# A change to a kernel

A Trainium2 kernel in Tile for eight cores. Each change is traced through the code before it is run; then its result is given, and at the end why.

## The inputs

From the reference program:

~~~python
D_MODEL = 1024
BATCH = 1
SEQ = 512
DEPTH = 2
D_MIX = 1024
MLA_HEADS = 8
QK_NOPE = 64
QK_ROPE = 32
QK_HEAD = QK_NOPE + QK_ROPE
V_HEAD = 64
Q_LORA = 384
KV_LORA = 256
MLA_WIDTH = MLA_HEADS * V_HEAD
ROPE_THETA = 10000.0
Q_BLOCK = 128
POOL_WINDOWS = (2, 4, 8, 16)
POOL_GROUPS = len(POOL_WINDOWS)
POOL_WIDTH = D_MIX - MLA_WIDTH
POOL_GROUP_DIM = POOL_WIDTH // POOL_GROUPS
D_IN = Q_LORA + KV_LORA + QK_ROPE + POOL_WIDTH
D_FF = 2816
EPS = 1e-6
kernel_name = "hybrid_mla_pool_macaron_encoder"
_drawn_inputs = setup_float32
def setup_float32(seed: int = 0) -> dict:
    key = jax.random.key(0)
    ks = jax.random.split(key, 20)
    f32 = jnp.float32
    def w(k, shape, fan_in):
        return jax.random.normal(k, shape, f32) * (fan_in ** -0.5)
    def gain(k, shape):
        return 1.0 + 0.02 * jax.random.normal(k, shape, f32)
    return {
        "x": jax.random.normal(ks[0], (BATCH, SEQ, D_MODEL), f32),
        "ffn1_norm": gain(ks[1], (DEPTH, D_MODEL)),
        "ffn1_w_gu": w(ks[2], (DEPTH, D_MODEL, 2 * D_FF), D_MODEL),
        "ffn1_w_down": w(ks[3], (DEPTH, D_FF, D_MODEL), D_FF),
        "mix_norm": gain(ks[4], (DEPTH, D_MODEL)),
        "w_in": w(ks[5], (DEPTH, D_MODEL, D_IN), D_MODEL),
        "q_lat_norm": gain(ks[6], (DEPTH, Q_LORA)),
        "kv_lat_norm": gain(ks[7], (DEPTH, KV_LORA)),
        "w_uq": w(ks[8], (DEPTH, Q_LORA, MLA_HEADS * QK_HEAD), Q_LORA),
        "w_uk": w(ks[9], (DEPTH, KV_LORA, MLA_HEADS * QK_NOPE), KV_LORA),
        "w_uv": w(ks[10], (DEPTH, KV_LORA, MLA_HEADS * V_HEAD), KV_LORA),
        "q_norm": gain(ks[11], (DEPTH, QK_HEAD)),
        "k_norm": gain(ks[12], (DEPTH, QK_HEAD)),
        "w_pool": w(ks[13], (DEPTH, POOL_GROUPS, POOL_GROUP_DIM, POOL_GROUP_DIM), POOL_GROUP_DIM),
        "pool_scale": gain(ks[14], (DEPTH, POOL_WIDTH)),
        "w_out": w(ks[15], (DEPTH, D_MIX, D_MODEL), D_MIX),
        "ffn2_norm": gain(ks[16], (DEPTH, D_MODEL)),
        "ffn2_w_gu": w(ks[17], (DEPTH, D_MODEL, 2 * D_FF), D_MODEL),
        "ffn2_w_down": w(ks[18], (DEPTH, D_FF, D_MODEL), D_FF),
    }
def setup_float32(seed=0):
    import zlib
    import numpy as np
    out = dict(_drawn_inputs(seed))
    spreads = {}
    factors = {'ffn1_norm': 4.879,
     'mix_norm': 3.926,
     'q_lat_norm': 8.0,
     'kv_lat_norm': 8.0,
     'q_norm': 8.0,
     'k_norm': 8.0,
     'pool_scale': 4.023,
     'ffn2_norm': 6.246}
    for name, (base, spread) in spreads.items():
        noise = np.random.default_rng([zlib.crc32(name.encode()), seed]).standard_normal(out[name].shape)
        drawn = base * np.exp(spread * noise) if base else spread * noise
        out[name] = __import__('jax').numpy.asarray(drawn.astype(out[name].dtype))
    for name, factor in factors.items():
        out[name] = (out[name] * factor).astype(out[name].dtype)
    return out
def setup_inputs():
    return {k: jnp.asarray(v).astype(jnp.bfloat16) for k, v in setup_float32(0).items()}
~~~

## The kernel

This version passes the check below.

~~~python
import numpy as np
import ml_dtypes
import concourse.bass as bass
from concourse import mybir
ALL = ("core_a", "core_b", "hbm")
BF = mybir.dt.bfloat16
F32 = mybir.dt.float32
F16 = mybir.dt.float16
I32 = mybir.dt.int32
ACT = mybir.ActivationFunctionType
ALU = mybir.AluOpType
AX = mybir.AxisListType
GROUPS = [list(range(8))]
EPS = 1e-6
HID = 352
LAT = {"P": 0.2, "V": 0.13, "S": 0.2, "G": 0.4}
def input_shard_spec():
    return {
        "ffn1_w_down": (None, ALL, None),
        "ffn2_w_down": (None, ALL, None),
        "w_uq": (None, None, ALL),
        "w_uk": (None, None, ALL),
        "w_uv": (None, None, ALL),
        "w_pool": (None, ("core_a", "core_b"), None, "hbm"),
        "pool_scale": (None, ALL),
    }
def _rope_table():
    pos = np.arange(512, dtype=np.float32)
    inv = (10000.0 ** (-np.arange(0, 32, 2, dtype=np.float32) / 32)).astype(np.float32)
    ang = pos[:, None] * inv[None, :]
    c, s = np.cos(ang), np.sin(ang)
    tab = np.concatenate([c, c, -s, s], axis=1).astype(np.float32)
    return np.ascontiguousarray(tab.reshape(4, 128, 64).transpose(1, 0, 2))
def _band_table():
    out = np.zeros((8, 128, 5, 128), np.float32)
    for core in range(8):
        w = (2, 4, 8, 16)[core // 2]
        left, right = w // 2, w - 1 - w // 2
        full = np.zeros((512, 512), np.float32)
        for i in range(512):
            lo, hi = max(i - left, 0), min(i + right + 1, 512)
            full[lo:hi, i] = 1.0 / (hi - lo)
            full[i, i] -= 1.0
        blk = lambda a, b: full[a * 128 : a * 128 + 128, b * 128 : b * 128 + 128]
        out[core] = np.stack([blk(0, 0), blk(1, 1), blk(3, 3), blk(1, 0), blk(0, 1)], axis=1)
    return out.astype(ml_dtypes.bfloat16)
class Ev:
    def __init__(self):
        self.t = None
class Sched:
    def __init__(self):
        self.free = {"P": 0.0, "V": 0.0, "S": 0.0, "G": 0.0}
        self.threads = []
        self.n = 0
        self.prio = 0
    def spawn(self, gen, t, prio=None):
        ev = Ev()
        prio = self.prio if prio is None else prio
        self.n += 1
        self._next({"gen": gen, "prio": prio, "n": self.n, "ev": ev}, t, None)
        return ev
    def _next(self, th, t, eng):
        self.now = t + LAT.get(eng, 0.0)
        caller, self.prio = self.prio, th["prio"]
        now = self.now
        try:
            th["req"] = th["gen"].send(eng)
        except StopIteration:
            th["ev"].t = now
            return
        finally:
            self.prio, self.now = caller, now
        if isinstance(th["req"], tuple):
            th["req"], th["sp"] = {th["req"][0]: th["req"][1]}, th["req"][2] if len(th["req"]) > 2 else 0
        else:
            th["sp"] = th["req"].pop(None, 0) if isinstance(th["req"], dict) else 0
        same = eng == "P" and isinstance(th["req"], dict) and "P" in th["req"]
        th["t"] = t if same else self.now
        self.threads.append(th)
    def run(self):
        while self.threads:
            best = None
            for th in self.threads:
                r = th["req"]
                if isinstance(r, Ev):
                    if r.t is None:
                        continue
                    key = (max(th["t"], r.t), -1, 0, th["n"])
                    eng = None
                elif isinstance(r, float):
                    key, eng = (th["t"] + r, -1, 0, th["n"]), None
                else:
                    eng = min(r, key=lambda e: max(th["t"], self.free[e]) + r[e])
                    key = (max(th["t"], self.free[eng]), th["sp"], th["prio"], th["n"])
                if best is None or key < best[0]:
                    best = (key, th, eng)
            key, th, eng = best
            self.threads.remove(th)
            if eng is None:
                self._next(th, key[0], None)
            else:
                end = key[0] + th["req"][eng]
                self.free[eng] = end
                self._next(th, end, eng)
def kernel(tc, ins, outs):
    nc = tc.nc
    v, s, pe, sp = nc.vector, nc.scalar, nc.tensor, nc.sync
    out = outs[0]
    ident_d = nc.inline_tensor(np.eye(128).astype(ml_dtypes.bfloat16), name="ident_tab")
    rope_d = nc.inline_tensor(_rope_table(), name="rope_tab")
    band_d = nc.inline_tensor(_band_table(), name="band_tab")
    sc = Sched()
    with (
        tc.sbuf_pool(name="const", bufs=1) as cp,
        tc.sbuf_pool(name="wts", bufs=1) as wp,
        tc.sbuf_pool(name="act", bufs=2) as ap,
        tc.sbuf_pool(name="st", bufs=2) as stp,
        tc.psum_pool(name="ps", bufs=1) as pp,
    ):
        def bank(tag, dtype=F32, shape=None):
            return pp.tile(shape or [128, 512], dtype, tag=tag, bufs=1, name="bk" + tag)
        ident = cp.tile([128, 128], BF, name="ident")
        s.dma_start(out=ident[:], in_=ident_d[:, :])
        xrow = [ap.tile([128, 1024], BF, tag=f"fin{j}", bufs=1, name=f"xrow{j}") for j in range(4)]
        sp.dma_start(out=xrow[0][:], in_=ins["x"][0, 0:128, :])
        gsrc = cp.tile([48, 128], BF, name="gsrc")
        for n, key in enumerate(("ffn1_norm", "mix_norm", "ffn2_norm")):
            s.dma_start(
                out=gsrc[n * 16 : n * 16 + 16, :], in_=ins[key][:, :].rearrange("l (c d) -> (l c) d", c=8)
            )
        pid = nc.sync.partition_id()
        x0 = cp.tile([128, 4, 128], BF, name="x0")
        id16 = cp.tile([128, 128], F16, name="id16")
        id8 = cp.tile([128, 128], F16, name="id8")
        sel = cp.tile([128, 64], F16, name="sel")
        ones = cp.tile([128, 128], BF, name="ones")
        lones = cp.tile([128, 2], BF, name="lones")
        warm = cp.tile([128, 128], BF, name="warm")
        epsb = cp.tile([128, 1], F32, name="epsb")
        tabd = cp.tile([128, 2], F32, name="tabd")
        epsc = cp.tile([128, 2], F32, name="epsc")
        gains = cp.tile([128, 3, 2, 8], F32, name="gains")
        wgu = [wp.tile([128, 8, 2, 384], BF, name=f"wgu{i}") for i in range(3)]
        wdn = [wp.tile([128, 3, 1024], BF, name=f"wdn{i}") for i in range(3)]
        for w in wgu:
            nc.gpsimd.memset(w[:, :, :, HID:384], 0.0)
        def gu_dmas(f):
            l, key = f // 2, ("ffn1", "ffn2")[f % 2]
            o = []
            src = ins[key + "_w_gu"][l].rearrange("(c p) n -> p c n", p=128)
            for cc in range(4):
                for h in range(2):
                    o.append(
                        lambda cc=cc, h=h: sp.dma_start(
                            out=wgu[f % 3][:, cc * 2 : cc * 2 + 2, h, 0:HID],
                            in_=src[:, cc * 2 : cc * 2 + 2, bass.ds(pid * HID + h * 2816, HID)],
                        )
                    )
            return o
        def dn_dmas(f):
            l, key = f // 2, ("ffn1", "ffn2")[f % 2]
            dsrc = ins[key + "_w_down"][l]
            return [
                lambda t=t, k=k: sp.dma_start(out=wdn[f % 3][0:k, t, :], in_=dsrc[t * 128 : t * 128 + k, :])
                for t, k in ((0, 128), (1, 128), (2, 96))
            ]
        rope = cp.tile([128, 4, 64], F32, name="rope")
        band = cp.tile([128, 5, 128], BF, name="band")
        mixw = [{}, {}]
        win = wp.tile([128, 8, 1184], BF, name="win")
        def mix_dmas(l):
            m, o = mixw[l], []
            def tile(key, shape):
                m[key] = wp.tile(shape, BF, name=f"{key}_{l}")
                return m[key]
            def dma(dst, src, at=None):
                o.append((dst[0:1] if at is None else at, lambda: sp.dma_start(out=dst, in_=src)))
            wic = ins["w_in"][l].rearrange("(c p) n -> p c n", p=128)
            m["win"] = win
            uq, ukv = tile("uqb", [128, 3, 96]), tile("ukvb", [128, 2, 128])
            latg, qk = tile("latg", [128, 5]), tile("qkb", [128, 2, 96])
            pool, psb, wo = tile("pool", [128, 64]), tile("psb", [128, 1]), tile("out", [128, 1024])
            for c in range(8):
                dma(win[:, c, :], wic[:, c, :], win[0:1, c, 0:1])
            tp = lambda key: ins[key][l].rearrange("(t p) -> p t", p=128)
            wr = lambda key: ins[key][l].rearrange("(t p) n -> p t n", p=128)
            dma(uq[:], wr("w_uq"), uq[0:1, 0, 0:1])
            dma(ukv[:, :, 0:64], wr("w_uk"), ukv[0:1, 0, 0:1])
            dma(ukv[:, :, 64:128], wr("w_uv"), ukv[0:1, 0, 64:65])
            dma(latg[:, 0:3], tp("q_lat_norm"), latg[0:1, 0:1])
            dma(latg[:, 3:5], tp("kv_lat_norm"), latg[0:1, 3:4])
            dma(psb[64:128, :], ins["pool_scale"][l].unsqueeze(1), psb[64:65, :])
            dma(qk[:, 0, :], ins["q_norm"][l].partition_broadcast(128), qk[0:1, 0, 0:1])
            dma(qk[:, 1, :], ins["k_norm"][l].partition_broadcast(128), qk[0:1, 1, 0:1])
            if l == 0:
                dma(rope[:], rope_d[:, :, :], rope[0:1, 0, 0:1])
            if l == 0:
                dma(band[:], band_d[bass.ds(pid, 1), :, :, :].rearrange("o p b f -> (o p) b f"), band[0:1, 0, 0:1])
            dma(pool[:], ins["w_pool"][l, 0], pool[0:1, 0:1])
            dma(wo[0:64, :], ins["w_out"][l, bass.ds(pid * 64, 64), :], wo[0:1, 0:1])
            dma(wo[64:128, :], ins["w_out"][l, bass.ds(pid * 64 + 512, 64), :], wo[64:65, 0:1])
            big = [x for x in o if x[0].tensor.name == win.tensor.name]
            small = [x for x in o if x[0].tensor.name != win.tensor.name]
            n = len(big)
            return [[b] + small[i * len(small) // n : (i + 1) * len(small) // n] for i, b in enumerate(big)]
        def gate(*tiles):
            yield ("G", 0.1)
            for t in tiles:
                nc.gpsimd.memset(t, 0.0)
        def first_loads():
            for d in gu_dmas(0):
                d()
            sp.dma_start(out=xrow[1][:], in_=ins["x"][0, 128:256, :])
            for d in dn_dmas(0):
                d()
            for j in range(2, 4):
                sp.dma_start(out=xrow[j][:], in_=ins["x"][0, j * 128 : j * 128 + 128, :])
            for j in range(4):
                sp.dma_start(
                    out=x0[:, j, :],
                    in_=ins["x"][0, bass.ds(pid * 16 + 128 * j, 16), :].rearrange("r (c d) -> (r c) d", c=8),
                )
        first_loads()
        def loader():
            for t0, dt, groups in load_plan:
                if t0 > sc.now:
                    yield float(t0 - sc.now)
                for grp in groups:
                    if isinstance(grp, tuple):
                        grp[1].t = sc.now
                        continue
                    if isinstance(grp, Ev):
                        yield grp
                        continue
                    yield from gate(*[g[0] for g in grp])
                    for g in grp:
                        g[1]()
                    yield float(dt)
        def pairs(items, n):
            return [items[i : i + n] for i in range(0, len(items), n)]
        gud = lambda f: [(wgu[f % 3][0:1, cc * 2, h, 0:1], d) for (cc, h), d in zip(
            [(cc, h) for cc in range(4) for h in range(2)], gu_dmas(f))]
        dnd = lambda f: [(wdn[f % 3][0:1, t, 0:1], d) for t, d in enumerate(dn_dmas(f))]
        ffn0_done = Ev()
        pgo = [Ev(), Ev()]
        load_plan = [
            (8.0, 1.5, mix_dmas(0) + [("set", pgo[0])]),
            (26.0, 3.0, pairs(gud(1) + dnd(1), 2)),
            (48.0, 3.0, [ffn0_done] + pairs(gud(2) + dnd(2), 2)),
            (68.0, 2.5, mix_dmas(1) + [("set", pgo[1])]),
            (85.0, 4.0, pairs(gud(3) + dnd(3), 2)),
        ]
        def prep_mix(l):
            m = mixw[l]
            E = lambda dv, ds: {"V": dv, "S": ds}
            def ev(e, dst, src, scale=None):
                if e == "S":
                    s.activation(dst, src, ACT.Copy, scale=1.0 if scale is None else scale)
                elif scale is None:
                    v.tensor_copy(dst, src)
                else:
                    v.tensor_scalar(dst, src, scale, None, ALU.mult)
            lg = wp.tile([128, 5], F32, name=f"latgf{l}")
            ev((yield E(0.07, 0.2)), lg[:], m["latg"][:])
            m["uq"] = wp.tile([128, 3, 128], F16, name=f"wuq{l}")
            m["ukv"] = wp.tile([128, 2, 128], F16, name=f"wukv{l}")
            for t in range(3):
                ev((yield E(0.15, 0.2)), m["uq"][:, t, 0:96], m["uqb"][:, t, :], lg[:, t : t + 1])
            for t in range(2):
                ev((yield E(0.15, 0.2)), m["ukv"][:, t, :], m["ukvb"][:, t, :], lg[:, 3 + t : 4 + t])
            ev((yield E(0.1, 0.2)), m["uq"][:, :, 96:112], m["uq"][:, :, 80:96])
            ev((yield E(0.1, 0.2)), m["uq"][:, :, 112:128], m["uq"][:, :, 64:80])
            m["ps"] = wp.tile([128, 1], F32, name=f"pscale{l}")
            ev((yield E(0.07, 0.2)), m["ps"][64:128, :], m["psb"][64:128, :])
            g = wp.tile([128, 2, 96], F32, name=f"qkg{l}")
            ev((yield E(0.15, 0.2)), g[:, 0, :], m["qkb"][:, 0, :], 1.0 / 16)
            ev((yield E(0.15, 0.2)), g[:, 1, :], m["qkb"][:, 1, :], float(np.sqrt(96.0)))
            tab = wp.tile([128, 4, 256], F32, name=f"qktab{l}")
            for i, o_pe, o_n in ((0, 64, 0), (1, 128, 192)):
                bc = lambda a, b: g[:, i, a:b].unsqueeze(1).to_broadcast([128, 4, b - a])
                yield ("V", 0.35)
                v.tensor_copy(tab[:, :, o_n : o_n + 64], bc(0, 64))
                yield ("V", 0.25)
                v.tensor_tensor(tab[:, :, o_pe : o_pe + 32], rope[:, :, 0:32], bc(64, 96), ALU.mult)
                yield ("V", 0.15)
                v.tensor_tensor(tab[:, :, o_pe + 32 : o_pe + 48], rope[:, :, 32:48], bc(80, 96), ALU.mult)
                yield ("V", 0.15)
                v.tensor_tensor(tab[:, :, o_pe + 48 : o_pe + 64], rope[:, :, 48:64], bc(64, 80), ALU.mult)
            m["tab"] = tab
        def rsqrt(val, n, o):
            y = stp.tile([128, n], I32, tag=f"rs0_{n}", bufs=4, name="rs0")
            yield ("V", 0.08)
            v.tensor_scalar(y[:], val.bitcast(I32), -0.5, float(0x5F1FFFF9), ALU.mult, ALU.add)
            y = y[:].bitcast(F32)
            for it, (k0, k1) in enumerate(((-0.703952253, 0.703952253 * 2.38924456), (-0.5, 1.5))):
                a = stp.tile([128, n], F32, tag=f"rsa_{n}", bufs=4, name="rsa")
                b = stp.tile([128, n], F32, tag=f"rsb_{n}", bufs=4, name="rsb")
                y1 = stp.tile([128, n], F32, tag=f"rsy_{n}_{it}", bufs=4, name="rsy")
                yield ("V", 0.08)
                v.tensor_tensor(a[:], y, y, ALU.mult)
                yield ("V", 0.08)
                v.scalar_tensor_tensor(b[:], a[:], k0, val, ALU.mult, ALU.mult)
                yield ("V", 0.08)
                v.scalar_tensor_tensor(y1[:], b[:], k1, y, ALU.add, ALU.mult)
                y = y1[:]
            o[0] = y
        blocks = [
            [("aa", 0), ("pz", 0), ("la", 0)],
            [("ao", 0), ("xf", 1)],
            [("aa", 1), ("xf", 2), ("aa", 2), ("pz", 1), ("la", 1)],
            [("ao", 1), ("xf", 3)],
            [("aa", 3), ("fin", 0)],
        ]
        opened = {(k, j): Ev() for b in blocks for k in b for j in range(4)}
        cur = {"i": -1}
        def buffer(kind, j):
            if kind in ("aa", "ao"):
                return ap.tile([128, 8, 128], F16, tag="recv", bufs=8, name="recv")
            if kind == "xf":
                return ap.tile([128, 8, 128], F16, tag="xa", bufs=8, name="xa")
            if kind == "pz":
                return ap.tile([128, 8, 16], F16, tag=f"pz{j}", bufs=1, name="pz")
            if kind == "la":
                return ap.tile([128, 8, 96], F16, tag=f"la{j}", bufs=1, name="la")
            return ap.tile([128, 8, 128], BF, tag=f"fin{j}", bufs=1, name="fin")
        def open_block():
            cur["i"] += 1
            if cur["i"] == len(blocks):
                return
            keys = [(k, j) for k in blocks[cur["i"]] for j in range(4)]
            cur["buf"] = {key: buffer(key[0][0], key[1]) for key in keys}
            cur["cm"] = tc.collective(
                replica_groups=GROUPS, shared_outs=[b[:] for b in cur["buf"].values()], sems=len(keys)
            )
            cur["cc"] = cur["cm"].__enter__()
            cur["sem"] = dict(zip(keys, cur["cc"].sems))
            for key in keys:
                opened[key].t = sc.now
        def broadcast(key, src, out, **pat):
            yield opened[key]
            yield ("G", 0.1)
            dst = cur["buf"].pop(key)
            sem = cur["sem"][key]
            inc = cur["cc"].remote_dma_broadcast_einops(dst[:], src, remote_sem=sem, **pat)
            cur["cc"].wait_inc(sem, inc, acquire=[dst[:]])
            out.append(dst)
            if not cur["buf"]:
                cur["cm"].__exit__(None, None, None)
                open_block()
        def copy(e, dst, src, **kw):
            if e == "S":
                s.activation(dst, src, ACT.Copy, **kw)
            else:
                v.tensor_copy(dst, src)
        def eng(e):
            return v if e == "V" else nc.gpsimd
        def scaled(e, dst, src, scale):
            if e == "S":
                s.activation(dst, src, ACT.Copy, scale=scale)
            else:
                eng(e).tensor_scalar(dst, src, scale, None, ALU.mult)
        xT, xa = {}, {}
        tables = {}
        phases = {}
        for l in range(2):
            for kind in (1, 2):
                on = Ev()
                phases[("q", l, kind)] = {"on": on, "off": Ev(), "left": 6 if kind == 1 else 4}
            tables[l] = {"tanh": Ev(), "exp": Ev(), "nexp": 4, "nproj": 0, "exp_on": Ev(), "tanh_on": Ev()}
        def switch(after, func, ev):
            for e in after if isinstance(after, list) else [after]:
                yield e
            yield ("S", 1.35, -1)
            s.activation(tabd[:, 0:1], epsb[:], func)
            ev.t = sc.now
        def rnorm(j, kind, l, ps, o):
            if kind == 2 or (kind == 1 and j >= 2):
                ph = phases[("q", l, kind)]
                yield ph["on"]
                rt = stp.tile([128, 16], F32, tag="nrt", bufs=4, name="nrt")
                yield ("S", 0.2, -1)
                s.activation(rt[:], ps[:], ACT.Sqrt, scale=1.0 / 1024, bias=epsb[:])
                ph["left"] -= 1
                if ph["left"] == 0:
                    ph["off"].t = sc.now
                y = stp.tile([128, 16], F32, tag="nry", bufs=4, name="nry")
                yield ("V", 0.17, -2)
                v.reciprocal(y[:], rt[:])
                o[0] = y[:]
            else:
                val = stp.tile([128, 16], F32, tag="val", bufs=4, name="val")
                yield ("V", 0.08)
                v.tensor_scalar(val[:], ps[:], 1.0 / 1024, EPS, ALU.mult, ALU.add)
                yield from rsqrt(val[:], 16, o)
        def sumsq_rows(j, x, ps):
            sq = ap.tile([128, 8, 16], BF, tag=f"sq{j}", bufs=1, name="sq")
            yield ("S", 0.2, -2)
            s.activation(sq[:], x[:], ACT.Square)
            yield ("P", 0.2, -2)
            for c in range(8):
                pe.matmul(ps[:], lhsT=ones[:], rhs=sq[:, c, :], start=(c == 0), stop=(c == 7))
        def gain(kind, l):
            return gains[:, kind, l, :].unsqueeze(2).to_broadcast([128, 8, 16])
        def norm_gather(j, kind, l):
            x = xT[j]
            xg = ap.tile([128, 8, 16], F32, tag=f"xg{j}", bufs=1, name="xg")
            def gained():
                yield gready
                yield ("V", 0.2)
                v.tensor_tensor(xg[:], x[:], gain(kind, l), ALU.mult)
            eg = sc.spawn(gained(), sc.now - 0.15)
            ps = bank(f"a{j}", F32, [128, 16])
            yield from sumsq_rows(j, x, ps)
            o = [None]
            yield from rnorm(j, kind, l, ps, o)
            yield eg
            xn = ap.tile([128, 8, 16], F16, tag=f"xn{j}", bufs=2, name="xn")
            yield ("V", 0.2)
            v.tensor_tensor(xn[:], xg[:], o[0].unsqueeze(1).to_broadcast([128, 8, 16]), ALU.mult)
            o = []
            yield from broadcast(
                (("xf", 2 * l + kind // 2), j), xn[:].rearrange("p c r -> p (c r)"), o, repeat="R p f -> S p R f"
            )
            dst = o[0]
            xa[j] = lambda c: dst[:, :, c * 16 : c * 16 + 16]
            yield 1.7
        def first_norm(j):
            xr = xrow[j]
            junk = ap.tile([128, 1024], BF, tag=f"part{j}", bufs=1, name="xjunk")
            ss = stp.tile([128, 1], F32, tag="xss", bufs=4, name="xss")
            yield ("S", 1.0)
            s.activation(junk[:], xr[:], ACT.Square, accum_out=ss[:])
            val = stp.tile([128, 1], F32, tag="xval", bufs=4, name="xval")
            yield ("V", 0.08)
            v.tensor_scalar(val[:], ss[:], 1.0 / 1024, EPS, ALU.mult, ALU.add)
            o = [None]
            yield from rsqrt(val[:], 1, o)
            xs = ap.tile([128, 8, 128], F16, tag="recv", bufs=8, name="xs")
            yield ("V", 0.35)
            v.tensor_scalar(xs[:].rearrange("p c d -> p (c d)"), xr[:], o[0], None, ALU.mult)
            pta, ptb = bank(f"a{j}", F16, [128, 5, 128]), bank(f"b{j}", F16, [128, 3, 128])
            dst = ap.tile([128, 8, 128], F16, tag="xa", bufs=8, name="xa")
            g = gains[:, 0, 0, :]
            yield gready
            evs = []
            def ev_v():
                yield ("V", 0.76, -1)
                v.tensor_tensor(
                    dst[:, 0:5, :], pta[:], g[:, 0:5].unsqueeze(2).to_broadcast([128, 5, 128]), ALU.mult
                )
            def ev_s():
                for c in range(3):
                    yield ("S", 0.25, -1)
                    s.activation(dst[:, 5 + c, :], ptb[:, c, :], ACT.Copy, scale=g[:, 5 + c : 6 + c])
            for lo, hi, ps, ev in ((0, 5, pta, ev_v), (5, 8, ptb, ev_s)):
                yield ("P", 0.1 * (hi - lo), -1)
                for c in range(lo, hi):
                    pe.transpose(ps[:, c - lo, :], xs[:, c, :], id16[:])
                evs.append(sc.spawn(ev(), sc.now))
            for e in evs:
                yield e
            xa[j] = lambda c: dst[:, c, :]
        def load_xT(j):
            pt = bank(f"b{j}", BF, [128, 128])
            yield ("P", 0.1)
            pe.transpose(pt[:], x0[:, j, :], ident[:])
            t = ap.tile([128, 8, 16], F32, tag=f"xT{j}", bufs=2, name="xT")
            yield ("V", 0.2)
            v.tensor_copy(t[:], pt[:].rearrange("p (r c) -> p c r", c=8))
            xT[j] = t
        def evac_reduce(key, j, mm, dur, idm, pr, last=False, on_pe=True):
            part = ap.tile([128, 8, 8, 16], F16, tag=f"part{j}", bufs=1, name="part")
            evs = []
            def evac(ps, hf, eng):
                e = yield (eng or {"S": 0.48, "V": 0.6})
                src = ps[:].rearrange("p c (S r) -> p S c r", r=16)
                copy(e, part[:, :, hf * 4 : hf * 4 + 4, :], src)
            for hf in range(2):
                ps = bank(("a", "b")[hf] + str(j), F32, [128, 4, 128])
                yield ("P", dur * 4, pr)
                for c in range(4):
                    mm(ps[:, c, :], hf * 4 + c)
                evs.append(sc.spawn(evac(ps, hf, None), sc.now))
            yield evs[0]
            yield evs[1]
            if key[0] == "ao":
                done = tables[key[1]]
                done["nproj"] += 1
                if done["nproj"] >= 2 and done["nexp"] == 0 and done["exp"].t is None:
                    done["exp"].t = sc.now
            o = []
            yield from broadcast((key, j), part[:].rearrange("p S c r -> p S (c r)"), o, rearrange="R p S f -> S p R f")
            recv = o[0]
            arrive = sc.now + 1.6
            if j not in xT:
                yield from load_xT(j)
            yield float(max(0.0, arrive - sc.now))
            if on_pe:
                red = bank(f"a{j}", F32, [128, 128])
                yield ("P", 0.53, -1)
                for r in range(8):
                    pe.matmul(red[:], lhsT=idm[:], rhs=recv[:, r, :], start=(r == 0), stop=(r == 7))
            else:
                red = ap.tile([128, 128], F32, tag=f"red{j}", bufs=1, name="red")
                yield ("V", 1.14)
                v.tensor_reduce(red[:], recv[:].rearrange("p R f -> p f R"), AX.X, ALU.add)
            k = 8.0 if idm is id8 and not on_pe else 1.0
            yield ("V", 0.2, -2)
            rv = red[:].rearrange("p (c r) -> p c r", c=8)
            if last:
                xo = ap.tile([128, 16, 8], BF, tag=f"xo{j}", bufs=1, name="xo")
                v.scalar_tensor_tensor(xo[:].rearrange("p r c -> p c r"), rv, k, xT[j][:], ALU.mult, ALU.add)
                xT[j] = xo
                return
            xn = ap.tile([128, 8, 16], F32, tag=f"xT{j}", bufs=2, name="xT")
            v.scalar_tensor_tensor(xn[:], rv, k, xT[j][:], ALU.mult, ALU.add)
            xT[j] = xn
        def ffn(f, j, last=False):
            pr = 10 + 10 * f
            w, x = wgu[f % 3], xa[j]
            ba, bb = bank(f"a{j}", F32, [128, 2, 2, 128]), bank(f"b{j}", F32, [128, 2, 1, 128])
            th = ap.tile([128, 3, 128], F32, tag="th", bufs=2, name="th")
            sg = ap.tile([128, 3, 128], F32, tag="sg", bufs=3, name="sg")
            h = ap.tile([128, 3, 128], F16, tag=f"h{j}", bufs=1, name="h")
            def silu(t0, t1, ps):
                n = t1 - t0
                if f % 2 == 1:
                    yield tables[f // 2]["tanh_on"]
                yield ("S", 0.05 + 0.105 * n)
                s.activation(th[:, t0:t1], ps[:, 0], ACT.Tanh, scale=0.5)
                if f % 2 == 0 and j == 3 and t1 == 3:
                    tables[f // 2]["tanh"].t = sc.now
                yield ("V", 0.06 + 0.135 * n)
                v.scalar_tensor_tensor(sg[:, t0:t1], th[:, t0:t1], 1.0, ps[:, 0], ALU.add, ALU.mult)
                yield ("V", 0.06 + 0.135 * n)
                v.scalar_tensor_tensor(h[:, t0:t1], sg[:, t0:t1], 1.0 / 32, ps[:, 1], ALU.mult, ALU.mult)
            evs = []
            for t in range(3):
                for hh in range(2):
                    ps = ba[:, hh, t, :] if t < 2 else bb[:, hh, 0, :]
                    yield ("P", 0.53, pr)
                    for c in range(8):
                        pe.matmul(
                            ps,
                            lhsT=w[:, c, hh, t * 128 : t * 128 + 128],
                            rhs=x(c),
                            start=(c == 0),
                            stop=(c == 7),
                        )
                if t == 1:
                    evs.append(sc.spawn(silu(0, 2, ba), sc.now))
                if t == 2:
                    evs.append(sc.spawn(silu(2, 3, bb), sc.now))
            yield evs[0]
            yield evs[1]
            if f == 0 and j == 3:
                ffn0_done.t = sc.now
            def mm(ps, c):
                for t in range(3):
                    k = 128 if t < 2 else 96
                    pe.matmul(
                        ps,
                        lhsT=wdn[f % 3][0:k, t, c * 128 : c * 128 + 128],
                        rhs=h[0:k, t, :],
                        start=(t == 0),
                        stop=(t == 2),
                    )
            yield from evac_reduce(("aa", f), j, mm, 0.2, id8, pr - 5, last)
        heads = {
            "prow": wp.tile([128, 4, 128], F16, name="prow"),
            "qkT": wp.tile([128, 2, 4, 128], F16, name="qkT"),
            "vb": wp.tile([128, 4, 66], F16, name="vb"),
            "qk": wp.tile([128, 4, 2, 97], F16, name="qk"),
        }
        nc.gpsimd.memset(heads["qkT"][96:97, 1, :, :], -1.0)
        nc.gpsimd.memset(heads["vb"][:, :, 64:65], 1.0)
        mx = []
        for l in range(2):
            d = {"front": [Ev() for _ in range(4)], "prow_ev": [Ev() for _ in range(4)]}
            d["ay"] = [ap.tile([128, 128], F16, tag=f"ay{j}", bufs=2, name="ay") for j in range(4)]
            d.update(heads)
            mx.append(d)
        def pool(l, j):
            m, d = mixw[l], mx[l]
            prow, ay = d["prow"], d["ay"][j]
            for jj in range(max(0, j - 1), min(4, j + 2)):
                yield d["prow_ev"][jj]
            pm = bank(f"a{j}", F32, [128, 128])
            terms = [(j, 0 if j == 0 else (2 if j == 3 else 1))]
            if j < 3:
                terms.append((j + 1, 3))
            if j > 0:
                terms.append((j - 1, 4))
            yield ("P", 0.2, 3)
            for n, (jj, b) in enumerate(terms):
                pe.matmul(pm[:], lhsT=prow[:, jj, :], rhs=band[:, b, :], start=(n == 0), stop=(n == len(terms) - 1))
            mxd = ap.tile([128, 128], F16, tag="mxd", bufs=4, name="mxd")
            yield ("S", 0.16)
            s.activation(mxd[:], pm[:], ACT.Copy)
            py = bank(f"a{j}", F32, [128, 128])
            yield ("P", 0.07, 3)
            pe.matmul(py[64:128, :], lhsT=m["pool"][:], rhs=mxd[:], start=True, stop=True)
            yield ("S", 0.25)
            s.activation(ay[64:128, :], py[64:128, :], ACT.Copy, scale=m["ps"][64:128, :])
        def front(l, j):
            m, d, x = mixw[l], mx[l], xT[j]
            win = m["win"]
            lsq = ap.tile([128, 5, 128], BF, tag="lsq", bufs=2, name="lsq")
            lat = ap.tile([128, 6, 128], F16, tag="lat", bufs=2, name="lat")
            pr = 18 + 20 * l
            hi = -3 if j == 3 else -1
            rn = [None]
            pss = bank(f"a{j}", F32, [128, 16])
            def norm():
                yield from sumsq_rows(j, x, pss)
                yield from rnorm(j, 1, l, pss, rn)
            xg = ap.tile([128, 8, 16], F16, tag=f"xn{j}", bufs=2, name="xg16")
            e = yield ({"V": 0.2, "G": 0.45} if j < 3 else ("V", 0.2, -3))
            eng(e).tensor_tensor(xg[:], x[:], gain(1, l), ALU.mult)
            en = sc.spawn(norm(), sc.now - 0.33)
            def z(ps, n0):
                for c in range(8):
                    pe.matmul(ps, lhsT=win[:, c, n0 : n0 + 128], rhs=xg[:, c, :], start=(c == 0), stop=(c == 7))
            def prow():
                yield en
                za = bank(f"a{j}", F32, [128, 4, 16])
                for g in range(4):
                    yield ("P", 0.2, pr + 3)
                    z(za[:, g, :], 672 + 128 * g)
                zs = ap.tile([128, 4, 2, 16], F16, tag=f"zs{j}", bufs=1, name="zs")
                yield ("V", 0.2)
                v.tensor_tensor(
                    zs[:],
                    za[:].unsqueeze(2).to_broadcast([128, 4, 2, 16]),
                    rn[0].unsqueeze(1).unsqueeze(1).to_broadcast([128, 4, 2, 16]),
                    ALU.mult,
                )
                o = []
                yield from broadcast(
                    (("pz", l), j), zs[:].rearrange("p g h r -> p (g h) r"), o, rearrange="R p S f -> S p R f"
                )
                yield 1.2
                zr = bank(f"a{j}", F32, [128, 128])
                yield ("P", 0.07, 1)
                pe.matmul(zr[:], lhsT=o[0][:], rhs=id16[:], start=True, stop=True)
                yield ("S", 0.16)
                s.activation(d["prow"][:, j, :], zr[:], ACT.Copy)
                d["prow_ev"][j].t = sc.now
                if j == 3:
                    yield from pool(l, j)
            zb = bank(f"b{j}", F32, [128, 6, 16])
            for t in range(6):
                yield ("P", 0.2, pr - 3 if j < 3 else -1)
                z(zb[:, t, :], 128 * t if t < 5 else 544)
            lb = ap.tile([128, 6, 16], F16, tag=f"lb{j}", bufs=1, name="lb")
            yield en
            yield ("V", 0.17, -2)
            v.tensor_tensor(lb[:], zb[:], rn[0].unsqueeze(1).to_broadcast([128, 6, 16]), ALU.mult)
            ep = sc.spawn(prow(), sc.now)
            o = []
            yield from broadcast((("la", l), j), lb[:].rearrange("p t r -> p (t r)"), o, repeat="R p f -> S p R f")
            la = o[0]
            yield 1.7
            rows = lambda a, n: a[:, :, 0 : n * 16].rearrange("p R (t r) -> p t R r", t=n)
            yield prepped[l]
            def squares():
                e = yield ({"V": 0.41, "S": 0.62, "G": 1.5} if j < 3 else {"V": 0.41, "S": 0.62, None: hi})
                o = lsq[:].rearrange("p t (R r) -> p t R r", R=8)
                if e != "S":
                    eng(e).tensor_tensor(o, rows(la, 5), rows(la, 5), ALU.mult)
                else:
                    s.activation(o, rows(la, 5), ACT.Square)
            e = yield ({"V": 0.27, "G": 0.85} if j < 3 else ("V", 0.27, hi))
            eng(e).tensor_copy(lat[:].rearrange("p t (R r) -> p t R r", R=8), rows(la, 6))
            sqd = sc.spawn(squares(), sc.now - 0.4)
            ph = bank(f"b{j}", F32, [128, 322])
            yield ("P", 0.45, 1)
            for t in range(3):
                pe.matmul(ph[:, 0:128], lhsT=lat[:, t, :], rhs=m["uq"][:, t, :], start=(t == 0), stop=(t == 2))
            for t in range(2):
                pe.matmul(ph[:, 192:320], lhsT=lat[:, 3 + t, :], rhs=m["ukv"][:, t, :], start=(t == 0), stop=(t == 1))
            pe.matmul(ph[:, 128:192], lhsT=lat[:, 5, :], rhs=sel[:], start=True, stop=True)
            yield sqd
            yield ("P", 0.1, 1)
            for o, a, n in ((321, 0, 3), (320, 3, 2)):
                for t in range(n):
                    pe.matmul(
                        ph[:, o : o + 1],
                        lhsT=lsq[:, a + t, :],
                        rhs=lones[:, o - 320 : o - 319],
                        start=(t == 0),
                        stop=(t == n - 1),
                    )
            kv = ap.tile([128, 322], F32, tag="kv", bufs=4, name="kv")
            yield ("S", 0.33, hi)
            s.activation(kv[:], ph[:], ACT.Copy)
            ss = stp.tile([128, 4], F32, tag="ss", bufs=4, name="ss")
            tq = ap.tile([128, 256], F32, tag="tq", bufs=4, name="tq")
            def sumsq(col, lo, hi):
                junk = ap.tile([128, 96], BF, tag="junk", bufs=4, name="junk")
                yield ("S", 0.25, hi)
                s.activation(junk[:, 0 : hi - lo], kv[:, lo:hi], ACT.Square, accum_out=ss[:, col : col + 1])
            def gainrope():
                e = yield ("V", 0.34, hi)
                eng(e).tensor_tensor(tq[:], kv[:, 0:256], m["tab"][:, j, :], ALU.mult)
                pv = tq[:, 64:192].rearrange("p (a b) -> p a b", a=2)
                e = yield ("V", 0.14, hi)
                eng(e).tensor_tensor(pv[:, :, 0:32], pv[:, :, 0:32], pv[:, :, 32:64], ALU.add)
            eq = [sc.spawn(sumsq(*a), sc.now) for a in ((1, 128, 160), (2, 192, 256), (0, 0, 96))]
            val = stp.tile([128, 4], F32, tag="val3", bufs=4, name="val3")
            t1, t0 = val[:, 1:2], val[:, 3:4]
            tt = stp.tile([128, 1], F32, tag="tt", bufs=4, name="tt")
            yield ("V", 0.08, hi)
            v.tensor_tensor(val[:, 1:4:2], kv[:, 320:322], epsc[:], ALU.add)
            eg = sc.spawn(gainrope(), sc.now)
            for e in eq:
                yield e
            yield ("V", 0.08, hi)
            v.scalar_tensor_tensor(tt[:], ss[:, 1:2], t1, ss[:, 2:3], ALU.mult, ALU.add)
            yield ("V", 0.08, hi)
            v.scalar_tensor_tensor(val[:, 0:1], t0, EPS, ss[:, 0:1], ALU.mult, ALU.add)
            yield ("V", 0.08, hi)
            v.scalar_tensor_tensor(val[:, 2:3], t1, 96.0 * EPS, tt[:], ALU.mult, ALU.add)
            hq = phases[("q", l, 1)]
            yield hq["on"]
            rt = stp.tile([128, 3], F32, tag="hrt", bufs=4, name="hrt")
            yield ("S", 0.2, hi)
            s.activation(rt[:], val[:, 0:3], ACT.Sqrt)
            hq["left"] -= 1
            if hq["left"] == 0:
                hq["off"].t = sc.now
            r = stp.tile([128, 3], F32, tag="hry", bufs=4, name="hry")
            yield ("V", 0.08, hi)
            v.reciprocal(r[:], rt[:])
            qk = d["qk"]
            yield eg
            def kscale():
                e = yield ("V", 0.2, hi)
                eng(e).tensor_scalar(qk[:, j, 1, 64:96], tq[:, 128:160], rt[:, 1:2], r[:, 2:3], ALU.mult, ALU.mult)
            ek = sc.spawn(kscale(), sc.now)
            def vscale():
                e = yield {"S": 0.24, "V": 0.17, "G": 0.4, None: hi + 1}
                scaled(e, d["vb"][:, j, 0:64], kv[:, 256:320], r[:, 1:2])
            def qscale():
                yield ("V", 0.1, hi)
                v.tensor_scalar(qk[:, j, 0, 0:96], tq[:, 0:96], r[:, 0:1], None, ALU.mult)
            eqs = sc.spawn(qscale(), sc.now)
            e = yield {"S": 0.24, "V": 0.15, None: hi}
            scaled(e, qk[:, j, 1, 0:64], tq[:, 192:256], r[:, 2:3])
            evv = sc.spawn(vscale(), sc.now)
            yield ek
            yield eqs
            pt = bank(f"b{j}", F16, [96, 2, 128])
            yield ("P", 0.14, 1)
            for i in range(2):
                pe.transpose(pt[:, i, :], qk[:, j, i, 0:96], id16[:])
            e = yield {"S": 0.25, "V": 0.25, None: hi}
            copy(e, d["qkT"][0:96, :, j, :], pt[:])
            yield evv
            yield ep
        def attend(l, j):
            m, d = mixw[l], mx[l]
            qk, qkT, vb, prow = d["qk"], d["qkT"], d["vb"], d["prow"]
            qT, kT = qkT[:, 0, :, :], qkT[:, 1, :, :]
            ay = d["ay"][j]
            ps = bank(f"a{j}", F32, [128, 512])
            yield ("P", 0.27, 2)
            pe.matmul(ps[:], lhsT=qT[0:96, j, :], rhs=kT[0:96, :, :], start=True, stop=True)
            yield ("V", 0.6)
            v.tensor_reduce(qk[:, j, 0, 96:97], ps[:], AX.X, ALU.max)
            pt = bank(f"a{j}", F16, [97, 128])
            yield ("P", 0.07, 1)
            pe.transpose(pt[:], qk[:, j, 0, :], id16[:])
            yield ("V", 0.1)
            v.tensor_copy(qT[96:97, j, :], pt[96:97, :])
            st = bank(f"b{j}", F32, [128, 4, 128])
            yield ("P", 0.27, 1)
            for t in range(4):
                pe.matmul(st[:, t, :], lhsT=kT[0:97, t, :], rhs=qT[0:97, j, :], start=True, stop=True)
            tb = tables[l]
            yield tb["exp_on"]
            pT = ap.tile([128, 4, 128], F16, tag=f"pT{j}", bufs=1, name="pT")
            yield ("S", 0.48)
            s.activation(pT[:], st[:], ACT.Exp, scale=16.0)
            tb["nexp"] -= 1
            po = bank(f"a{j}", F32, [128, 65])
            yield ("P", 0.15, 1)
            for t in range(4):
                pe.matmul(po[:], lhsT=pT[:, t, :], rhs=vb[:, t, 0:65], start=(t == 0), stop=(t == 3))
            rc = stp.tile([128, 1], F32, tag="rc", bufs=4, name="rc")
            yield ("V", 0.07)
            v.reciprocal(rc[:], po[:, 64:65])
            av = ap.tile([128, 64], F16, tag="av", bufs=4, name="av")
            yield ("V", 0.12)
            v.tensor_scalar(av[:], po[:, 0:64], rc[:], None, ALU.mult)
            pa = bank(f"a{j}", F16, [64, 128])
            yield ("P", 0.07, 1)
            pe.transpose(pa[:], av[:], id16[:])
            yield ("V", 0.12)
            v.tensor_copy(ay[0:64, :], pa[:])
            def mm(dst, c):
                pe.matmul(dst, lhsT=m["out"][:, c * 128 : c * 128 + 128], rhs=ay[:], start=True, stop=True)
            yield from evac_reduce(("ao", l), j, mm, 0.07, id16, 4)
        gready = Ev()
        def consts():
            yield ("V", 0.1)
            v.memset(ones[:], 1.0)
            v.memset(warm[:], 1.0)
            v.memset(epsb[:], EPS)
            v.memset(lones[:, 0:1], 1.0 / 256)
            v.memset(lones[:, 1:2], 0.25)
            v.memset(epsc[:, 0:1], EPS)
            v.memset(epsc[:, 1:2], 96.0 * EPS)
            gps = bank("b0", BF, [128, 48])
            yield ("P", 0.1)
            pe.transpose(gps[:], gsrc[:], ident[0:48, 0:48])
            yield ("V", 0.1)
            v.tensor_copy(gains[:].rearrange("p a b c -> p (a b c)"), gps[:])
            gready.t = sc.now
            yield ("V", 0.2)
            v.tensor_copy(id16[:], ident[:])
            yield ("V", 0.2)
            v.tensor_scalar(id8[:], ident[:], 8.0, None, ALU.mult)
            yield ("V", 0.2)
            for o, a, n in ((0, 96, 32), (32, 112, 16), (48, 96, 16)):
                v.tensor_copy(sel[:, o : o + n], ident[:, a : a + n])
        def chunk(j):
            for l in range(2):
                if l == 0:
                    yield from first_norm(j)
                else:
                    yield from norm_gather(j, 0, l)
                stage[(2 * l, j)].t = sc.now
                yield from ffn(2 * l, j)
                yield from front(l, j)
                mx[l]["front"][j].t = sc.now
                if j < 3:
                    yield from pool(l, j)
                for e in mx[l]["front"]:
                    yield e
                yield from attend(l, j)
                stage[("x", l, j)].t = sc.now
                yield from norm_gather(j, 2, l)
                stage[(2 * l + 1, j)].t = sc.now
                yield from ffn(2 * l + 1, j, l == 1)
            xo = xT[j]
            pt = bank(f"a{j}", BF, [128, 128])
            yield ("P", 0.1)
            pe.transpose(pt[:], xo[:].rearrange("p r c -> p (r c)"), ident[:])
            xr = ap.tile([128, 128], BF, tag=f"xr{j}", bufs=1, name="xr")
            yield ("V", 0.12)
            v.tensor_copy(xr[:], pt[:])
            o = []
            yield from broadcast((("fin", 0), j), xr[:], o, repeat="R p f -> S p R f")
            fin = o[0]
            sp.dma_start(
                out=out[0, j * 128 : j * 128 + 128, :].rearrange("(R r) (c d) -> (r c) R d", r=16, c=8),
                in_=fin[:],
            )
        stage = {}
        for f in range(4):
            for j in range(4):
                stage[(f, j)] = Ev()
        for l in range(2):
            for j in range(4):
                stage[("x", l, j)] = Ev()
        def keep_warm(begin, end):
            if begin is not None:
                yield begin
            ps = bank("b0", F32, [128, 128])
            while end.t is None:
                yield ("P", 0.1, 99)
                if end.t is None:
                    pe.matmul(ps[:], lhsT=warm[:], rhs=warm[:], start=True, stop=True)
        def late(gen, t):
            yield t
            yield from gen
        ET = mybir.EngineType
        with tc.manual_schedule(engines={ET.PE, ET.Activation, ET.DVE, ET.Pool}):
            sc.spawn(consts(), 0.0, 0)
            prepped = [sc.spawn(late(prep_mix(l), pgo[l]), 0.0, 9) for l in range(2)]
            for j in range(4):
                sc.spawn(chunk(j), (0.3, 5.4, 8.6, 9.6)[j], j)
            for l in range(2):
                sc.spawn(keep_warm(stage[("x", l, 0)], stage[(2 * l + 1, 0)]), 0.0, 99)
            sc.spawn(loader(), 0.0, 9)
            for l in range(2):
                tb, q1, q2 = tables[l], phases[("q", l, 1)], phases[("q", l, 2)]
                sc.spawn(switch(tb["tanh"], ACT.Sqrt, q1["on"]), 0.0, 9)
                sc.spawn(switch(mx[l]["front"], ACT.Exp, tb["exp_on"]), 0.0, 9)
                sc.spawn(switch(tb["exp"], ACT.Sqrt, q2["on"]), 0.0, 9)
                sc.spawn(switch(q2["off"], ACT.Tanh, tb["tanh_on"]), 0.0, 9)
            sc.now = 0.0
            open_block()
            sc.run()
~~~

## The check

Each version is built for the chip and then run in the instruction-level simulator with its race detector on. The run must end, and the outputs must be finite and agree with the reference within bounds. A version can fail by a data race, a semaphore race, a deadlock, NaN or inf, wrong values, a read of memory that it has not written, or a refusal by the build. The simulator fills memory that was never written with NaN and refuses most reads of bytes that still belong to an earlier tile. Tile gives a tile its slot at its first write; tiles of one tag take their slots in the order in which the code first writes them, while other ready work may be reordered; a deadlock over slots is found when the kernel is built.

## Change 1, to the kernel above

~~~diff
--- before.py
+++ after.py
@@ -650,7 +650,7 @@
                     yield from pool(l, j)
             zb = bank(f"b{j}", F32, [128, 6, 16])
             for t in range(6):
-                yield ("P", 0.2, pr - 3 if j < 3 else -1)
+                yield ("P", 0.2, (0, pr - 3, pr - 3, -1)[j])
                 z(zb[:, t, :], 128 * t if t < 5 else 544)
             lb = ap.tile([128, 6, 16], F16, tag=f"lb{j}", bufs=1, name="lb")
             yield en
~~~

### Trace

1. One hunk, in `front`. The priority of the six `zb` requests becomes `(0, pr - 3, pr - 3, -1)[j]`. For `j` = 1, 2 and 3 the values stay `pr - 3`, `pr - 3` and -1. For `j` = 0 it goes from `pr - 3` (15 in layer 0, 35 in layer 1) to 0. It touches bank `b0` (`zb`), reads of `win` and `xg`, and the order in which code is emitted. No shape, tag, semaphore or index changes.

2. What the number does: the request has a third element, so `_next` stores it as `sp`. The key is `(max(th["t"], self.free[eng]), th["sp"], th["prio"], th["n"])`. While PE is busy, every waiting thread shares the same first term, so `sp` decides. The up groups of layer 0's first FFN (`f` = 0) use `pr = 10`, its down groups 5. At 15, chunk 0 loses to both. At 0, it beats both and goes in at the next PE slot.

3. Is bank `b0` a hazard? In chunk 0, `load_xT` and the down projection used `b0` earlier and their readers were emitted before `front` begins. `ph` on `b0` is emitted after `lb` has read `zb`. `keep_warm` starts only at `stage[("x", l, 0)]`, after attention. This order lies inside one chunk and is unaffected.

4. Who writes what `z` reads? `z` issues `lhsT=win[:, c, n0 : n0 + 128]` for c = 0..7, so even the first group needs all eight slices. The writers are `dma(win[:, c, :], ...)` in `mix_dmas(0)`, called by `loader`. Does an event hold `z` until these exist? `pgo[0]` feeds `prepped[0]`, but `yield prepped[l]` comes after the `la` broadcast. Nothing before `z` waits on it, so only modeled time places the reads after the DMAs.

5. Loader times. The entry begins at 8.0. Each group takes G 0.1, latency 0.4, then the DMAs, then 1.5: a period of 2.0. Slice 0 is emitted at 8.5, slice 1 at 10.5, slice 4 at 16.5, slice 6 at 20.5, slice 7 at 22.5. Contention on G can only move them later.

6. Chunk 0 times, first part. Start 0.3; the square ends at 1.3, visible 1.5. Eight small V steps at 0.21 give 3.18; `xs` gives 3.66. Transposes end at 4.16 and 4.46. The third `ev_s` waits for chunk 1's square (5.4 to 6.4) and is seen at 6.85. The first four up groups end at 8.97. Chunk 1's transposes (sp -1) take PE to 9.77, then two more groups to 10.83.

7. Second part. The last `silu` finishes near 12.1 to 12.8. Two down halves of 0.8 with sp 5 end near 13.7, the evacuation near 14.4 to 14.6. Broadcast with G latency gives about 15.1. The arrival delay of 1.6 gives about 16.7. The reduction (0.53, sp -1) and the residual update give about 18.1, and `xg` about 18.4. The first `z` is then ready near 18.4.

8. Old priority at that point: PE still has up and down groups of chunks 1 to 3. Their transposes and FFN come to about 5.6 each, 16.8 in all, beside chunk 0's 4.8 and reductions, counted from about 7. PE therefore stays loaded well past 22.5, and sp 15 holds chunk 0 behind it. That agrees with the passing version.

9. New priority: the first `z` waits at most for one request in progress, 0.53 or 0.8, and is emitted near 19. Slice 7 has a modeled emission of 22.5 and slice 6 of 20.5. The matmul on `win[:, 7, ...]` thus enters the program before its gate memset and DMA. In layer 0 this single `win` tile has no earlier content in that slice, and its initial memsets do not exist; only `wgu` is padded. A dependency tracker sees a read followed by a write, so the DMA is held behind the read. The accesses are ordered, but the read finds unwritten bytes.

10. Layer 1: `win` holds layer 0 weights, so an early read there would give wrong values rather than an unwritten read; it comes later in any case.

11. Weighing: shared tags such as `lat` and `lsq` may also see another order, but no cycle is shown. The estimate has a margin of roughly 3.5 µs against contention in the model. The forecast is that PE reads never-written slices of `win` in `front(0, 0)`, met before any NaN reaches an output.

Verdict before the run: it reads memory that it has not written, or goes out of bounds (chance of passing: 12 in 100).

### Result

The version read memory that it had not written, or went out of bounds.

~~~text
concourse.bass_interp.WorkerFailure: Worker process crashed during simulation: 1 (exit code 1), 2 (exit code 1), 3 (exit code 1), 4 (exit code 1), 5 (exit code 1), 6 (exit code 1), 7 (exit code 1), 8 (exit code 1)
Worker 1 raised RuntimeError: Attempt to read data for sbuf tensor win_144 (id: 31) accessed memory that's uninitialized
(The other workers' errors are in this exception's `raised`, and on stderr.)
~~~

## Trying a fix

Step 9 found this fault: `win_144` in the message is the one `win` tile, whose late slices `z` reads in `front(0, 0)` before `loader` emits their DMAs. Step 4's missing event has to be supplied; `pgo[l]`, set after every group of `mix_dmas(l)`, serves both layers.

~~~diff
--- before.py
+++ after.py
@@ -649,4 +649,5 @@
                 if j == 3:
                     yield from pool(l, j)
+            yield pgo[l]
             zb = bank(f"b{j}", F32, [128, 6, 16])
             for t in range(6):
~~~

Both the `zb` groups and those of `prow`, spawned later, now follow all eight slice loads in program order; priority 0 stays. `loader` waits only on time, G and `ffn0_done`, so no cycle of events arises. Chunk 0 resumes near 24 in layer 0. The remaining risk is another emission order for the two-slot tags `lat`, `lsq` and `th`: three overlapping uses could deadlock. Chunks 1 to 3 keep their lower urgency, so this looks unlikely. Chance of passing: 84 in 100.

The patched version passed the check.

The run confirms that `yield pgo[l]` closes the unwritten read and that no slot deadlock follows; nothing ran on a chip. The patch cures the fault and keeps priority 0. The sentence before the run that chunks 1 to 3 keep their lower urgency is wrong for chunk 3: its -1 goes ahead of 0. It gives up any `z` between `xg`, near 18.4, and 24.0, 1.5 past the last slice's emission. `wgu` and `wdn` from f = 1 on still rest on modelled time: `ffn` yields on no event from `loader`.

## Why change 1 failed

The deciding rule comes from the code and the message: this scheduler's modelled time fixes emission order, and a read emitted before the first write of its bytes sees unwritten bytes. Before the change only queueing protected the read: with sp 15, chunk 0 lost PE slots to the other chunks' up groups (10) and down groups (5). A chip would be harmed too: PE would multiply whatever SBUF held (not run).

The trace in hindsight. The forecast was right, and by the true cause. Steps 4, 5 and 9 decided it, and the period of 2.0 holds when recounted. Step 6 leaves out the last V request of `consts`, which holds V from 1.42 to 1.62, so chunk 0's first V step starts at 1.62 and not at 1.5. Its 3.18, 3.66, 4.16, 4.46, 6.85, 8.97, 9.77 and 10.83 become 3.30, 3.78, 4.28, 4.58, 6.93, 9.05, 9.85 and 10.91, and chunk 1's square runs from 5.48 to 6.48. A shift of about 0.1 does not move the finding. Step 9 is false in "waits at most for one request in progress": `sumsq_rows` asks with sp -2 and reductions with -1, and both go ahead of sp 0. The same slip is in step 2, "goes in at the next PE slot". Neither moves the finding. Step 8's steady PE load is an estimate, not a trace of ready times. Step 10's possible early read in layer 1 was not run; the patched version closes it, since `yield pgo[l]` also covers l = 1. The result settles the doubt about margin in step 11.

To carry over. When a priority changes in a kernel whose modelled clock decides emission order, check that each reader yields on an event set after its loads are emitted, or recount that its modelled time still falls after them. Dependency tracking cannot supply a write that is emitted after the read.
